# A change to a kernel

A Trainium2 kernel in Tile. Each change is traced through the code before it is run; then its result is given, and at the end why.

## The inputs

From the reference program:

~~~python
D_MODEL = 1024
BATCH = 1
SEQ = 256
DEPTH = 2
GRID_W = 64
CTX_LEN = 256
CHUNK = 128
GM_WIDTH = D_MODEL
GM_GROUPS = 8
GM_GROUP_DIM = GM_WIDTH // GM_GROUPS
DA_HEADS = 8
DA_HEAD_DIM = 64
DA_V_DIM = 2 * DA_HEAD_DIM
DA_QK_WIDTH = DA_HEADS * 2 * DA_HEAD_DIM
DA_V_WIDTH = DA_HEADS * DA_V_DIM
ATTN_BLOCK = 128
ROPE_BASE = 10000.0
RW_HEAD = 64
RW_WIDTH = D_MODEL
RW_HEADS = RW_WIDTH // RW_HEAD
DECAY_LORA = 64
AAA_LORA = 64
GATE_LORA = 160
N_BRANCH = 3
D_FF = ((8 * D_MODEL + 3 * 256 - 1) // (3 * 256)) * 256
RMS_EPS = 1e-6
GN_EPS = 64e-5
GM_COLS = 2 * GM_WIDTH
DA_COLS = 2 * DA_QK_WIDTH + DA_V_WIDTH
RW_COLS = 3 * RW_WIDTH + 2 * DECAY_LORA + 2 * AAA_LORA + GATE_LORA
GATE_COLS = N_BRANCH * D_MODEL
P_TOTAL = GM_COLS + DA_COLS + RW_COLS + GATE_COLS
P_SPLITS = [GM_COLS, GM_COLS + DA_COLS, GM_COLS + DA_COLS + RW_COLS]
kernel_name = 'hybrid_gmlp_diffattn_rwkv7_dit_block'
~~~

The reference program's inputs, by name, type and shape:

~~~text
x: float32 [1, 256, 1024]
c: float32 [1, 1024]
ctx: float32 [1, 256, 1024]
c_ctx: float32 [1024]
ada_w: float32 [2, 1024, 6144]
ada_b: float32 [2, 6144]
norm1_g: float32 [2, 1024]
norm2_g: float32 [2, 1024]
w_in: float32 [2, 1024, 11680]
gm_v_g: float32 [2, 1024]
gm_ws: float32 [2, 8, 128, 128]
gm_bs: float32 [2, 8, 128]
da_q_g: float32 [2, 64]
da_k_g: float32 [2, 64]
da_lambda: float32 [2, 4, 64]
da_subln_g: float32 [2, 128]
rw_mu: float32 [2, 3488]
rw_w0: float32 [2, 2, 1024]
rw_w2: float32 [2, 2, 64, 1024]
rw_a0: float32 [2, 2, 1024]
rw_a2: float32 [2, 2, 64, 1024]
rw_g2: float32 [2, 160, 1024]
rw_kk: float32 [2, 1024]
rw_ka: float32 [2, 1024]
rw_rk: float32 [2, 16, 64]
rw_ln_w: float32 [2, 1024]
rw_ln_b: float32 [2, 1024]
w_br_a: float32 [2, 1024, 1024]
w_br_b: float32 [2, 1024, 1024]
w_br_c: float32 [2, 1024, 1024]
w_o: float32 [2, 1024, 1024]
ffn_wi: float32 [2, 1024, 5632]
ffn_wo: float32 [2, 2816, 1024]
~~~

## The kernel

This version passes the check below. Parts that the changes do not touch are left out, as marked.

~~~python
import math
from contextlib import ExitStack
import numpy as np
import concourse.bass as bass
import concourse.tile as tile
from concourse import mybir
from concourse._compat import with_exitstack
F32 = mybir.dt.float32
F32R = mybir.dt.float32r
AF = mybir.ActivationFunctionType
ALU = mybir.AluOpType
AX = mybir.AxisListType
PSUM = bass.MemoryType.PSUM
DRAM = bass.MemoryType.DRAM
DEPTH = 2
D = 1024
KT = 8
DFF = 2816
FT = 22
CH = 32
NCH = 8
RMS_EPS = 1e-6
GN_EPS = 64e-5
# ... lines 24 to 27 left out
NV = 171
C_ID, C_BO, C_MG, C_MN, C_ML, C_RS = 0, 128, 256, 384, 448, 480
NC_ = 744
def pair_cols(p):
    return [RW0 + 128 * p, RW0 + 1024 + 128 * p, RW0 + 2048 + 128 * p]
# ... lines 33 to 106 left out
def pack_lora(i):
    res = np.zeros((DEPTH, 8, 128, 512), np.float32)
    for l in range(DEPTH):
        for p in range(8):
            s = slice(p * 128, p * 128 + 128)
            res[l, p, :, 0:128] = i["rw_w2"][l][:, :, s].reshape(128, 128)
            res[l, p, :, 128:256] = i["rw_a2"][l][:, :, s].reshape(128, 128)
            res[l, p, :, 256:384] = i["rw_g2"][l][:128, s]
            res[l, p, :32, 384:512] = i["rw_g2"][l][128:, s]
    return res
# ... lines 117 to 122 left out
    slot, s = rr // 32, rr % 32
# ... lines 124 to 136 left out
def rope_tables():
    n = 256
    row = (np.arange(n) // 64).astype(np.float32)
    colp = (np.arange(n) % 64).astype(np.float32)
    inv = (np.float32(10000.0) ** (-np.arange(0, 32, 2, dtype=np.float32) / np.float32(32))).astype(np.float32)
    ang = np.concatenate([row[:, None] * inv, colp[:, None] * inv], -1).astype(np.float32)
    ang = np.concatenate([ang, ang], -1)
    cos, sin = np.cos(ang).T.astype(np.float32), np.sin(ang).T.astype(np.float32)
    sg = np.where(np.arange(64) < 32, -1.0, 1.0).astype(np.float32)[:, None]
    sin = sin * sg
    return np.ascontiguousarray(np.concatenate([np.concatenate([cos, cos], 0), np.concatenate([sin, sin], 0)], 1))
def rev(ap):
    return ap[:, ::-1]
def v8(ap):
    return ap.rearrange("p (j i) -> p j i", i=32)
class Kern:
    def __init__(self, ctx, tc, a, npg=67, dbg=None, stop=None):
        self.tc, self.nc, self.a = tc, tc.nc, a
        self.dbg = dbg or {}
        self.stop = stop
        self.sb = ctx.enter_context(tc.tile_pool(name="sb", bufs=1))
        self.ps = ctx.enter_context(tc.tile_pool(name="ps", bufs=1, space=PSUM))
        self.dr = ctx.enter_context(tc.tile_pool(name="dr", bufs=1, space=DRAM))
        self.npg = npg
        self.n = 0
        self.nhp = 16
        self.wi_ = 0
        self.plan = [u for l in range(DEPTH) for u in plan(l)]
        self.raw, self.hl = {}, {}
        self.dma_i, self.spl_i = 0, 0
        self.use = 0
    def nm(self, s):
        self.n += 1
        return f"{s}_{self.n}"
    def pg(self, s, dt=F32, shape=(128, 512)):
        return self.sb.tile(list(shape), dt, tag="pg", name=self.nm(s), bufs=self.npg)
    def hp(self, s, w=256):
        return self.sb.tile([128, w], F32, tag="hp", name=self.nm(s), bufs=self.nhp)
    def ct(self, s, shape, dt=F32):
        return self.sb.tile(list(shape), dt, tag=s, name=s)
    def sm(self, s, w=8):
        return self.sb.tile([128, w], F32, tag="sm", name=self.nm(s), bufs=24)
    def bank(self, tag, bufs, s, shape=(128, 512)):
        return self.ps.tile(list(shape), F32, tag=tag, name=self.nm(s), bufs=bufs)
    def mm_(self, s="mm"):
        return self.bank("mm", 2, s)
    def rs_(self, s="rs", shape=(128, 512)):
        return self.bank("rs", 2, s, shape)
    def at_(self, s="at", shape=(128, 512)):
        return self.bank("at", 2, s, shape)
    def act(self, out, in_, f=AF.Identity, bias=0.0, scale=1.0, **k):
        return self.nc.scalar.activation(out=out, in_=in_, func=f, bias=bias, scale=scale, **k)
    def tt(self, out, a, b, op=ALU.mult):
        return self.nc.vector.tensor_tensor(out, a, b, op=op)
    def ts(self, out, a, s1, s2=None, op0=ALU.mult, op1=None, eng=None):
        e = eng or self.nc.vector
        if s2 is None:
            return e.tensor_scalar(out, a, s1, None, op0=op0)
        return e.tensor_scalar(out, a, s1, s2, op0=op0, op1=op1)
    def stt(self, out, a, s, b, op0=ALU.mult, op1=ALU.mult):
        return self.nc.vector.scalar_tensor_tensor(out=out, in0=a, scalar=s, in1=b, op0=op0, op1=op1)
    def mm(self, out, lhsT, rhs, start=True, stop=True):
        return self.nc.tensor.matmul(out, lhsT, rhs, start=start, stop=stop)
    def dump(self, name, ap):
        if name in self.dbg:
            self.nc.sync.dma_start(out=self.dbg[name], in_=ap)
    def _dma(self, upto):
        while self.dma_i <= min(upto, len(self.plan) - 1):
            i = self.dma_i
            t = self.sb.tile([128, 1024], F32, tag="wr", name=self.nm("wr"), bufs=2)
            self.nc.sync.dma_start(out=t, in_=self.a["W"][i])
            self.raw[i] = t
            self.dma_i += 1
    def _split(self, upto):
        while self.spl_i <= min(upto, len(self.plan) - 1):
            i = self.spl_i
            self._dma(i + 1)
            if self.plan[i][0] != "ada":
                r = self.raw.pop(i)
                hi = self.sb.tile([128, 1024], F32R, tag="wh", name=self.nm("wh"), bufs=2)
                lo = self.sb.tile([128, 1024], F32R, tag="wl", name=self.nm("wl"), bufs=2)
                self.act(hi, r)
                e = self.nc.gpsimd if i % 3 == 2 else self.nc.vector
                e.tensor_tensor(lo, r, hi.bitcast(F32), op=ALU.subtract)
                self.hl[i] = (hi, lo)
            self.spl_i += 1
    def wget(self, *key):
        i = self.wi_
        assert self.plan[i] == key, (self.plan[i], key)
        self.wi_ += 1
        self._dma(i + 1)
        self._split(i + 1)
        if key[0] == "ada":
            return self.raw.pop(i)
        return self.hl.pop(i)
    def split(self, src, nm, n0=0, n1=512, eng=None):
        hi, lo = self.pg(nm + "h", F32R), self.pg(nm + "l", F32R)
        self.act(hi[:, n0:n1], src)
        (eng or self.nc.vector).tensor_tensor(lo[:, n0:n1], src, hi[:, n0:n1].bitcast(F32), op=ALU.subtract)
        return hi, lo
    def fm(self, key, rhs, n0, n1, box):
        hi, lo = self.wget(*key)
        ps = self.mm_()
        for k in range(8):
            h, w = hi[:, k * 128:k * 128 + 128], lo[:, k * 128:k * 128 + 128]
            xh, xl = rhs[k][0][:, n0:n1], rhs[k][1][:, n0:n1]
            self.mm(ps[:, n0:n1], h, xh, k == 0, False)
            self.mm(ps[:, n0:n1], h, xl, False, False)
            self.mm(ps[:, n0:n1], w, xh, False, k == 7)
            if k == 3:
                yield 1.3 * (n1 - n0) * 5
        box.append(ps)
    def tm(self, key, rhs, nch, box):
        banks = [self.mm_() for _ in range(nch // 2)]
        for h in range(2):
            hi, lo = self.wget(*key, h)
            for c in range(nch):
                o = banks[c // 2][:, (c % 2) * 256:(c % 2) * 256 + 256]
                for k in range(4):
                    xh, xl = (t[:, c * 128:c * 128 + 128] for t in rhs[h * 4 + k])
                    wh, wl = hi[:, k * 256:k * 256 + 256], lo[:, k * 256:k * 256 + 256]
                    st = h == 0 and k == 0 and c % 2 == 0
                    self.nc.tensor.matmul(o, xh, wh, start=st, stop=False, skip_group_check=True)
                    self.nc.tensor.matmul(o, xh, wl, start=False, stop=False, skip_group_check=True)
                    self.nc.tensor.matmul(o, xl, wh, start=False, stop=h == 1 and k == 3, skip_group_check=True)
                yield 1300
        box.append(banks)
    def rsqrt(self, out, v, w, tag):
        y0, y2 = self.hp(tag + "y0", w) if w <= 256 else self.pg(tag + "y0"), self.hp(tag + "y2", w) if w <= 256 else self.pg(tag + "y2")
        y0, y2 = y0[:, :w], y2[:, :w]
        self.act(y0, v, AF.Abs_reciprocal_sqrt)
        self.act(y2, y0, AF.Square)
        self.stt(y2, y2, -0.5, v)
        self.stt(out, y2, 1.5, y0, ALU.add, ALU.mult)
    def norm(self, l, which, x, n, h_out):
        A, B = self.nA[which], self.nB[which]
        ps = self.rs_("nrm")
# ... lines 274 to 281 left out
        for k in range(8):
            xr = self.pg("xr")
            self.tt(xr[:, :n], x[k][:, :n], r[:, :n])
            for s in range(n // 256):
                c = slice(s * 256, s * 256 + 256)
                self.ts(xr[:, c], xr[:, c], A[:, s, k:k + 1], B[:, s, k:k + 1], ALU.mult, ALU.add)
            h_out.append(self.split(xr[:, :n], "h", 0, n))
            yield 0
    def ada_round(self, l, r):
        nc = self.nc
        ps = self.at_("ada")
        for k in range(8):
            u = [self.wget("ada", l, r, k, g) for g in range(2)]
            for g in range(4):
                self.mm(ps[32 * g:32 * g + 32, :], self.sil[:, k, :], u[g // 2][:, (g % 2) * 512:(g % 2) * 512 + 512], k == 0, k == 7)
            yield 800
        t = self.pg("adat")
        self.act(t, ps)
        yield 0
        pt = self.at_("adaT", (128, 4, 128))
        for cc in range(4):
            nc.tensor.transpose(pt[:, cc, :], t[:, cc * 128:cc * 128 + 128], self.ident)
        yield 400
        for v in range(2):
            o = self.mod[l][:, v, r * 16:r * 16 + 16].rearrange("p (g c) -> p g c", c=4)
            i = pt.rearrange("p c (g m) -> p g c m", m=32)[:, :, :, v]
            b = self.vec[l][:, V_ADAB + r * 16:V_ADAB + r * 16 + 16].rearrange("p (g c) -> p g c", c=4)
            self.tt(o, i, b, ALU.add)
        if r == 0:
            self.coef(l, 0, 8, 0, V_N1)
        if r == 1:
            for v in range(2):
                self.ts(self.gh[l][:, 0, v, :], self.mod[l][:, v, 16:24], 0.5)
        if r == 2:
            self.coef(l, 1, 32, 24, V_N2)
            for v in range(2):
                self.ts(self.gh[l][:, 1, v, :], self.mod[l][:, v, 40:48], 0.5)
        yield 0
    def coef(self, l, which, sc, sh, vg):
        for v in range(2):
            self.stt(self.cA[l][:, which, v, :], self.mod[l][:, v, sc:sc + 8], 1.0, self.vec[l][:, vg:vg + 8], ALU.add, ALU.mult)
            self.nc.vector.tensor_copy(self.cB[l][:, which, v, :], self.mod[l][:, v, sh:sh + 8])
    def setup(self):
# ... lines 325 to 365 left out
        self.xsT = [self.dr.tile([16, 128, 32], F32, name=f"xsT{i}", tag=f"xsT{i}") for i in range(2)]
        self.xs = [self.dr.tile([16, 128, 32], F32, name=f"xs{i}", tag=f"xs{i}") for i in range(2)]
        self.ns = [self.dr.tile([16, 128, 32], F32, name=f"ns{i}", tag=f"ns{i}") for i in range(2)]
        for t in self.xsT + self.xs:
            nc.sync.dma_start(out=t.rearrange("j p t -> p j t"), in_=z.rearrange("p (j t) -> p j t", t=32))
        d = lambda n, s: self.dr.tile(s, F32, name=n, tag=n)
        self.d_u, self.d_gv = d("d_u", [8, 128, 512]), d("d_gv", [4, 128, 1024])
        self.d_q, self.d_k, self.d_v = d("d_q", [8, 128, 512]), d("d_k", [8, 128, 512]), d("d_v", [4, 128, 1024])
        self.d_g, self.d_c = d("d_g", [24, 128, 512]), d("d_c", [8, 128, 512])
        self.d_x = d("d_x", [8, 128, 512])
# ... lines 376 to 378 left out
    def shift(self, ps, l, m, n, z):
        d = self.der[l]
        self.act(z[:, :n], ps[:, :n], scale=d[:, m:m + 1])
        pd = self.pad[self.padi % 2]
        self.padi += 1
        g = n // 256
        self.act(pd[:, :g, 1:257], ps[:, :n].rearrange("p (g i) -> p g i", i=256), scale=d[:, 28 + m:29 + m])
        z3 = z[:, :n].rearrange("p (g i) -> p g i", i=256)
        self.tt(z3, z3, pd[:, :g, 0:256], ALU.add)
        self.tt(z3, z3, pd[:, :g, 2:258], ALU.add)
# ... lines 389 to 391 left out
        for i, nm in enumerate(("w", "a", "g", "g2")):
# ... lines 393 to 425 left out
        ps = self.rs_("gg")
# ... lines 427 to 437 left out
        yield 1300
    def pair_colsg(self, l, h, p):
        for i, c in enumerate(pair_cols(p)):
            n = 512 if i or l < DEPTH - 1 else 256
            box = []
            yield from self.fm(("win", l, c), h, 0, n, box)
            t = self.pg("z" + "rkv"[i])
            self.shift(box[0], l, i * 8 + p, n, t)
            self.nc.sync.dma_start(out=self.d_z[p, i][:, :n], in_=t[:, :n])
            yield 2600
        self.z.add(p)
    def prep(self, l, g, seg, out):
        nc = self.nc
# ... lines 451 to 455 left out
        st = {"T": {}, "KBT": {}, "l": l, "g": g, "seg": seg, "full": full}
        while not all(p in self.z and p in self.zp for p in pairs):
            yield "wait"
        zs, kks = [], []
        for p in pairs:
            zt = [self.hp("z" + "rkv"[i]) if i or full else None for i in range(3)]
            for i in range(3):
                if zt[i] is not None:
                    nc.sync.dma_start(out=zt[i], in_=self.d_z[p, i][:, sl])
            zs.append(zt)
        raw, sq, ps = self.pg("kraw"), self.pg("ksq"), self.rs_("kss")
# ... lines 467 to 485 left out
        for q, p in enumerate(pairs):
# ... lines 487 to 503 left out
            for d in range(2):
# ... lines 505 to 509 left out
                cs, E, Ei = (self.sb.tile([128, 264], F32, tag="ep", name=self.nm("ep"), bufs=6) for _ in range(3))
# ... lines 511 to 515 left out
                nc.gpsimd.tensor_copy(st["Pt"][:, (d * 2 + q) * 8:(d * 2 + q) * 8 + 8], E3[:, :, 32])
# ... lines 517 to 521 left out
                KB = self.pg("KB", shape=(128, 8, 2, 32))
                self.tt(KB[:, :, sK, :], v8(kd), Ei3[:, :, 1:33])
                self.stt(KB[:, :, sB, :], v8(kb), 0.5, Ei3[:, :, 1:33])
                T = [self.pg("T", shape=(128, 2, 4, 64)) for _ in range(2)]
# ... lines 526 to 535 left out
                for j in range(8):
                    self.mm(ps[64:128, j, :w], KB[0:64, j, :, :].rearrange("p s i -> p (s i)"), T[j // 4][0:64, 0, j % 4, :w])
                    self.mm(ps[0:64, j, :w], KB[64:128, j, :, :].rearrange("p s i -> p (s i)"), T[j // 4][64:128, 1, j % 4, :w])
                yield 1
                mg = self.cst[:, C_MG + 64 * d:C_MG + 64 * d + w]
                for hf in range(2):
                    js = slice(4 * hf, 4 * hf + 4)
                    self.tt(T[hf][64:128, 0, :, :w], ps[64:128, js, :w], mg[64:128].unsqueeze(1).to_broadcast([64, 4, w]))
                    self.tt(T[hf][0:64, 1, :, :w], ps[0:64, js, :w], mg[0:64].unsqueeze(1).to_broadcast([64, 4, w]))
                N = self.hp("N")
                mn = self.cst[:, C_MN + 32 * d:C_MN + 32 * d + 32]
                self.tt(v8(N), ps[:, :, 0:32], mn.unsqueeze(1).to_broadcast([128, 8, 32]))
                for h in range(2):
                    uq = 3 - (h * 2 + d)
                    nc.sync.dma_start(out=self.ns[q][0:8, 32 * uq:32 * uq + 32, :].rearrange("j p t -> p j t"), in_=v8(N)[32 * uq:32 * uq + 32])
                st["Nt"][q, d] = N
                st["T"][q, d] = T
                pk = self.rs_("pk", (128, 4, 128))
                kbf = KB.rearrange("p j s i -> p (j s i)")
                for m in range(4):
                    nc.tensor.transpose(pk[:, m, :], kbf[:, m * 128:m * 128 + 128], self.ident)
                yield 1
                kt = self.pg("KBT", shape=(128, 4, 2, 64))
                self.act(kt[64:128, :, 1, :], pk[64:128, :, 0:64])
                self.act(kt[64:128, :, 0, :], pk[0:64, :, 0:64])
# ... lines 561 to 564 left out
            if full:
# ... lines 566 to 568 left out
                self.stt(t2, zr, v_[:, V_RK + p:V_RK + p + 1], s)
                ps = self.rs_("bs")
                self.mm(ps[:, 0:256], self.bones, t2)
                yield 1
                self.tt(st["bon"][:, q * 256:q * 256 + 256], ps[:, 0:256], zv)
        L = self.sb.tile([128, 16, 16], F32, tag="L", name=self.nm("L"), bufs=1)
# ... lines 575 to 580 left out
        W = self.lw
        for s in range(14, -1, -1):
            n = 15 - s
            tmp = self.sb.tile([128, 16, 16], F32, tag="ltmp", name=self.nm("ltmp"), bufs=1)
            self.tt(tmp[:, :n, :n], W[:, s + 1:, s + 1:].rearrange("p t c -> p c t"), L[:, s, s + 1:].unsqueeze(1).to_broadcast([128, n, n]))
            nc.vector.tensor_reduce(out=W[:, s, s + 1:], in_=tmp[:, :n, :n], op=ALU.add, axis=AX.X)
            if s % 5 == 0:
                yield 1
        Wt = self.sb.tile([128, 16, 16], F32, tag="Wt", name=self.nm("Wt"), bufs=1)
        self.nc.vector.tensor_copy(Wt, W.rearrange("p a b -> p b a"))
        for src, dst in ((W, self.xsT), (Wt, self.xs)):
            for q in range(2):
                for b in range(2):
                    o = dst[q][0:8].rearrange("j (u r) t -> (j u) r t", r=32)
                    nc.sync.dma_start(out=o[:, 16 * b:16 * b + 16, 16 * b:16 * b + 16], in_=src[q * 64 + b * 32:q * 64 + b * 32 + 32])
        X16T, X16 = self.pg("X16T", shape=(128, 2, 8, 32)), self.pg("X16", shape=(128, 2, 8, 32))
        for q in range(2):
            nc.sync.dma_start(out=X16T[:, q], in_=self.xsT[q][0:8].rearrange("j p t -> p j t"))
            nc.sync.dma_start(out=X16[:, q], in_=self.xs[q][0:8].rearrange("j p t -> p j t"))
        for _ in range(3):
            yield 1
        ps = self.rs_("lv", (128, 2, 8, 32))
        for q in range(2):
            for j in range(8):
                for uq in range(4):
                    r = slice(32 * uq, 32 * uq + 32)
                    d = (3 - uq) % 2
                    self.mm(ps[r, q, j, :], v8(st["Nt"][q, d])[r, j, :], X16[r, q, j, :])
        yield 1
        Wp = self.pg("Wp", shape=(128, 16, 32))
        ml = self.cst[:, C_ML:C_ML + 32].unsqueeze(1).to_broadcast([128, 16, 32])
        self.tt(Wp, ps.rearrange("p q j t -> p (q j) t"), ml)
        yield 1
        ps = self.rs_("lv2", (128, 2, 8, 32))
# ... lines 615 to 623 left out
    def put_v(self, st, j, dst):
        hf, c = divmod(j, 4)
        for hd in range(4):
            h, d = divmod(hd, 2)
            vq = 32 * ((3 - hd) ^ 1)
            self.nc.gpsimd.tensor_copy(dst[vq:vq + 32, hd, :, :], st["V"][d][32 * c:32 * c + 32, :, hf, h, :])
    def chain(self, st, Sn):
# ... lines 631 to 633 left out
        Pt = st["Pt"].rearrange("p (d q j) -> p d q j", d=2, q=2)
        last = st["seg"] == 0
        yy = None
        for j in range(8):
# ... lines 638 to 647 left out
            for q in range(2):
                for hd in range(4):
                    h, d = divmod(hd, 2)
                    r = slice(32 * (3 - hd), 32 * (3 - hd) + 32)
                    self.mm(zc[r, q, :], T[q, d][j // 4][:, h, j % 4, 0:32], cur[:, hd, q, :])
            yield 1
            Z = self.sb.tile([128, 2, 64], F32, tag="Z", name=self.nm("Z"), bufs=2)
            self.nc.vector.tensor_copy(Z, zc)
            yield 1
            for q in range(2):
                for hd in range(4):
                    r = slice(32 * (3 - hd), 32 * (3 - hd) + 32)
                    self.mm(uc[r, q, :], XT[r, q, j, :], Z[r, q, :])
            yield 1
            for hd in range(4):
                r = slice(32 * (3 - hd), 32 * (3 - hd) + 32)
                if hd % 2:
                    self.act(cur[r, hd, :, :], uc[r])
                else:
                    self.nc.vector.tensor_copy(cur[r, hd, :, :], uc[r])
            yield 1
            if not (last and j == 7):
                for q in range(2):
                    for d in range(2):
                        for h in range(2):
                            o, r = slice(64 * h, 64 * h + 64), slice(64 - 64 * h, 128 - 64 * h)
                            self.mm(sc[o, d, q, :], KBT[q, d][r, j // 2, j % 2, :], cur[r, h * 2 + d, q, :])
            if full:
                if j % 4 == 0:
                    yy = self.bank("yy", 1, "yy", (128, 2, 2, 128))
                for q in range(2):
                    for d in range(2):
                        for h in range(2):
                            o = slice(64 * h, 64 * h + 64)
                            self.mm(yy[o, d, q, (j % 4) * 32:(j % 4) * 32 + 32], cur[:, h * 2 + d, q, :], T[q, d][j // 4][:, h, j % 4, 32:64])
            yield 1
            if not (last and j == 7):
                tmp = self.sb.tile([128, 2, 2, 64], F32, tag="stmp", name=self.nm("stmp"), bufs=2)
                self.tt(tmp, sc, Sn[0], ALU.add)
                for h in range(2):
                    r = slice(64 * h, 64 * h + 64)
                    pb = Pt[r, :, :, j].unsqueeze(3).to_broadcast([64, 2, 2, 64])
                    self.tt(nxt[r, 2 * h:2 * h + 2, :, :], tmp[r], pb)
                Sx = self.sb.tile([128, 2, 2, 64], F32, tag="Sn", name=self.nm("Sn"), bufs=2)
                nc.gpsimd.tensor_tensor(Sx, tmp, Pt[:, :, :, j].unsqueeze(3).to_broadcast([128, 2, 2, 64]), op=ALU.mult)
                Sn[0] = Sx
                yield 1
            if full and j % 4 == 3:
                y = st["y"].rearrange("p (q t) -> p q t", q=2)
                if j == 3:
                    self.act(y[:, :, 0:128], yy[:, 0])
                    self.act(y[:, :, 128:256], yy[:, 1, :, ::-1])
                else:
                    self.tt(y[:, :, 128:256], y[:, :, 128:256], yy[:, 0], ALU.add)
                    self.tt(y[:, :, 0:128], y[:, :, 0:128], yy[:, 1, :, ::-1], ALU.add)
                yield 1
    def rw_out(self, st):
        l, g, seg = st["l"], st["g"], st["seg"]
        v_ = self.vec[l]
        sl = slice(seg * 256, seg * 256 + 256)
        y, bon = st["y"], st["bon"]
        ps = self.rs_("gm")
        self.mm(ps, self.bones, y)
        yield 1
        dv = self.pg("gd")
        self.stt(dv, ps, -1.0 / 64, y, ALU.mult, ALU.add)
        sq = self.pg("gsq")
        self.act(sq, dv, AF.Square)
        yield 1
        ps = self.rs_("gv")
        self.mm(ps, self.bones, sq)
        yield 1
        v = self.pg("gvv")
        self.ts(v, ps, 1.0 / 64, GN_EPS, ALU.mult, ALU.add)
        r = self.pg("gr")
        self.rsqrt(r, v, 512, "gn")
        self.tt(dv, dv, r)
        yield 1
        for q in range(2):
            p = 2 * g + q
            c = slice(q * 256, q * 256 + 256)
            o = self.hp("gl")
            self.nc.sync.dma_start(out=o, in_=self.d_gl[p][:, sl])
            self.ts(dv[:, c], dv[:, c], v_[:, V_LNW + p:V_LNW + p + 1], v_[:, V_LNB + p:V_LNB + p + 1], ALU.mult, ALU.add)
            yield 1
            self.tt(dv[:, c], dv[:, c], bon[:, c], ALU.add)
            self.tt(dv[:, c], dv[:, c], o)
            self.nc.sync.dma_start(out=self.d_c[p][:, sl], in_=dv[:, c])
        yield 1
    def rwkv(self, l):
        ready = []
# ... lines 739 to 741 left out
        def preps():
            for i, (g, s) in enumerate(seq):
                while i > done[0] + 1:
                    yield "wait"
                yield from self.prep(l, g, s, ready)
                if s == 0:
                    self.prepped.append(g)
        def chains():
            Sn = [None]
            for i, (g, s) in enumerate(seq):
                while len(ready) <= i:
                    yield "wait"
                if s == 1:
                    Sn[0] = self.sb.tile([128, 2, 2, 64], F32, tag="Sn", name=self.nm("Sn"), bufs=2)
                    self.nc.gpsimd.memset(Sn[0], 0.0)
                    for h in range(2):
                        self.nc.gpsimd.memset(self.svu[self.si % 3][64 * h:64 * h + 64, 2 * h:2 * h + 2, :, :], 0.0)
                yield from self.chain(ready[i], Sn)
                if ready[i]["full"]:
                    outq.append(ready[i])
                done[0] += 1
        def outs():
            n = 8 if l < DEPTH - 1 else 4
            for i in range(n):
                while not outq:
                    yield "wait"
                yield from self.rw_out(outq.pop(0))
        return [chains(), preps(), outs()]
    def other_cols(self, l, h):
        n = 512 if l < DEPTH - 1 else 256
        nc = self.nc
        def fm(c, n_, dst, gate=False):
            box = []
            yield from self.fm(("win", l, c), h, 0, n_, box)
            t = self.pg("ev")
            if gate:
                self.act(t[:, :n_], box[0][:, :n_], AF.Tanh, scale=0.5)
            else:
                self.act(t[:, :n_], box[0][:, :n_])
            nc.sync.dma_start(out=dst[:, :n_], in_=t[:, :n_])
            yield 1300
        def tm(c, n_, dst, g):
            box = []
            yield from self.tm(("wtm", l, c), h, n_ // 128, box)
            for i, b in enumerate(box[0]):
                t = self.pg("evt", shape=(128, 2, 256))
                self.act(t, b.rearrange("p (c n) -> p c n", c=2))
                nc.sync.dma_start(out=dst[2 * i:2 * i + 2, :, g * 256:g * 256 + 256].rearrange("c p n -> p c n"), in_=t)
            yield 100
        for j in range(8):
            yield from fm(GM0 + 128 * j, n, self.d_u[j])
        for g in range(4):
            yield from tm(GM0 + 1024 + 256 * g, n, self.d_gv, g)
        for j in range(8):
            yield from fm(DA0 + 128 * j, n, self.d_q[j])
            yield from fm(DA0 + 1024 + 128 * j, 512, self.d_k[j])
        for g in range(4):
            yield from tm(DA0 + 2048 + 256 * g, 512, self.d_v, g)
        for j in range(24):
            yield from fm(GT0 + 128 * j, n, self.d_g[j], True)
    def gmlp(self, l, ah):
        nc = self.nc
        n = 512 if l < DEPTH - 1 else 256
        nch = n // 128
        ws = [self.pg("ws"), self.pg("ws")]
        bs = [self.pg("bs"), self.pg("bs")]
        vg = [self.pg("vg"), self.pg("vg")]
        for i in range(2):
            nc.sync.dma_start(out=ws[i], in_=self.a["WS"][l][:, i * 512:i * 512 + 512])
            nc.sync.dma_start(out=bs[i], in_=self.a["BS"][l, i * 512:i * 512 + 512].partition_broadcast(128))
            nc.sync.dma_start(out=vg[i], in_=self.a["VG"][l, i * 512:i * 512 + 512].partition_broadcast(128))
        vt = []
        u = []
        for j in range(8):
            t = self.pg("u")
            nc.sync.dma_start(out=t[:, :n], in_=self.d_u[j][:, :n])
            u.append(t)
        sums = self.sm("gs")
        for c in range(nch):
            ts_ = [self.pg("gv"), self.pg("gv")]
            for i in range(2):
                nc.sync.dma_start(out=ts_[i], in_=self.d_gv[c][:, i * 512:i * 512 + 512])
                self.act(ts_[i], ts_[i], AF.Gelu)
                sq = self.pg("gsq")
                self.act(sq, ts_[i], AF.Square, accum_out=sums[:, 2 * c + i:2 * c + i + 1])
            vt.append(ts_)
        for j in range(8):
            self.act(u[j][:, :n], u[j][:, :n], AF.Gelu)
        yield 1
        v = self.sm("gsv")
        s2 = sums.rearrange("p (c i) -> p c i", i=2)
        self.tt(v[:, 0:nch], s2[:, 0:nch, 0], s2[:, 0:nch, 1], ALU.add)
        self.ts(v[:, 0:nch], v[:, 0:nch], 1.0 / D, RMS_EPS, ALU.mult, ALU.add)
        r = self.sm("gr")
        self.rsqrt(r[:, 0:nch], v[:, 0:nch], nch, "g")
        for c in range(nch):
            for i in range(2):
                self.stt(vt[c][i], vt[c][i], r[:, c:c + 1], vg[i])
        yield 1
        for g in range(8):
            ps = self.at_("gf")
            for c in range(nch):
                self.mm(ps[:, c * 128:c * 128 + 128], vt[c][g // 4][:, (g % 4) * 128:(g % 4) * 128 + 128], ws[g // 4][:, (g % 4) * 128:(g % 4) * 128 + 128])
            f = self.pg("f")
            f3 = f[:, :n].rearrange("p (c t) -> p c t", t=128)
            self.tt(f3, ps[:, :n].rearrange("p (c t) -> p c t", t=128), bs[g // 4][:, (g % 4) * 128:(g % 4) * 128 + 128].unsqueeze(1).to_broadcast([128, nch, 128]), ALU.add)
            self.tt(f[:, :n], f[:, :n], u[g][:, :n])
            if f"a{l}" in self.dbg:
                nc.sync.dma_start(out=self.dbg[f"a{l}"][g][:, :n], in_=f[:, :n])
            ah.append(self.split(f[:, :n], "a", 0, n))
            yield 872
    def attn(self, l, bh):
        nc = self.nc
        full = l < DEPTH - 1
        nq = 512 if full else 256
        v_ = self.vec[l]
        lam_init = 0.8 - 0.6 * math.exp(-0.3 * l)
        cs = self.pg("rope")
        nc.sync.dma_start(out=cs, in_=self.a["RO"])
        cos, sin = cs[:, 0:256], cs[:, 256:512]
        pr, nl = self.sm("lam"), self.sm("nlam")
        lam = v_[:, V_LAM:V_LAM + 4]
        self.tt(pr[:, 0:1], lam[:, 0:1], lam[:, 1:2])
        self.tt(pr[:, 1:2], lam[:, 2:3], lam[:, 3:4])
        ps = self.at_("lam")
# ... lines 867 to 869 left out
        sg = self.sm("sg")
        self.ts(sg[:, 0:1], v_[:, V_SUB:V_SUB + 1], 1.0 - lam_init)
        qk = {}
        for hd in range(8):
            for nm, src, n, gcol in (("q", self.d_q, nq, V_QG), ("k", self.d_k, 512, V_KG)):
                t = self.pg(nm)
                nc.sync.dma_start(out=t[:, :n], in_=src[hd][:, :n])
                sq = self.pg("qsq")
                self.act(sq[:, :n], t[:, :n], AF.Square)
                ps = self.at_("qss")
                self.mm(ps[:, :n], self.bones, sq[:, :n])
                yield 858
                v = self.pg("qv")
                self.ts(v[:, :n], ps[:, :n], 1.0 / 64, RMS_EPS, ALU.mult, ALU.add)
                self.rsqrt(sq[:, :n], v[:, :n], n, "q")
                self.stt(t[:, :n], t[:, :n], v_[:, gcol:gcol + 1], sq[:, :n])
# ... lines 886 to 890 left out
                self.tt(t[:, 0:256], t[:, 0:256], rt, ALU.add)
                qk[nm, hd] = t
                yield 0
        ob = []
        for hd in range(8):
            q, k = qk["q", hd], qk["k", hd]
            v = self.pg("v", shape=(128, 4, 128))
            nc.sync.dma_start(out=v, in_=self.d_v[:, :, hd * 128:hd * 128 + 128].rearrange("c p n -> p c n"))
            o = self.pg("o")
            for s in range(nq // 256):
                k0 = 0 if s == 0 else 256
                nk = 512 - k0
                nkt = nk // 128
                pdT = [self.pg("pdT") for _ in range(nkt // 2)]
                for qc in range(2):
                    t0 = s * 256 + qc * 128
                    pp, rr = [], []
                    for c in range(2):
# ... lines 909 to 912 left out
                        mx, p = self.sm("mx"), self.pg("p")
                        nc.vector.tensor_reduce(out=mx[:, 0:1], in_=ps[:, :nk], op=ALU.max, axis=AX.X)
                        self.ts(mx[:, 1:2], mx[:, 0:1], -0.125)
                        self.act(p[:, :nk], ps[:, :nk], AF.Exp, scale=0.125, bias=mx[:, 1:2], accum_out=mx[:, 2:3])
# ... lines 917 to 934 left out
        for hd in range(8):
# ... lines 936 to 940 left out
            yield 858
            self.ts(v[:, :nq], ps[:, :nq], 1.0 / 128, RMS_EPS, ALU.mult, ALU.add)
            self.rsqrt(sq[:, :nq], v[:, :nq], nq, "o")
            self.stt(o[:, :nq], o[:, :nq], sg[:, 0:1], sq[:, :nq])
            if f"b{l}" in self.dbg:
                nc.sync.dma_start(out=self.dbg[f"b{l}"][hd][:, :nq], in_=o[:, :nq])
            bh.append(self.split(o[:, :nq], "b", 0, nq))
            yield 0
    def branch(self, l, b, rhs, m):
        n = 512 if l < DEPTH - 1 else 256
        for j in range(8):
            gt = self.pg("gt")
            self.nc.sync.dma_start(out=gt[:, :n], in_=self.d_g["abc".index(b) * 8 + j][:, :n])
            box = []
            yield from self.fm(("br" + b, l, j), rhs, 0, n, box)
            if b == "a":
                t = self.pg("m")
                self.stt(t[:, :n], gt[:, :n], 1.0, box[0][:, :n], ALU.add, ALU.mult)
                m.append(t)
            else:
                self.stt(gt[:, :n], gt[:, :n], 1.0, box[0][:, :n], ALU.add, ALU.mult)
                self.tt(m[j][:, :n], m[j][:, :n], gt[:, :n], ALU.add)
            yield 1300
    def run(self, gen):
        for _ in gen:
            pass
    def merge(self, main, sides, gap):
        acc = 0.0
        sides = list(sides)
        for cost in main:
            acc += gap if cost == "wait" else cost
            while acc >= gap and sides:
                acc -= gap
# ... lines 974 to 985 left out
    def layer(self, l, x):
# ... lines 987 to 1008 left out
        def main():
            yield from self.lora_cols(l, h)
            for p in range(8):
                yield from self.lora_prod(l, p)
                yield from self.pair_colsg(l, h, p)
            self.zl = None
            yield from self.other_cols(l, h)
        self.merge(main(), self.rwkv(l), 2000)
        if self.stop == f"rw{l}":
            for j in range(8):
                nc.sync.dma_start(out=self.dbg[f"c{l}"][j][:, :n], in_=self.d_c[j][:, :n])
            return None
        h = None
        self.zl = self.svu = None
        def adas():
            yield from self.ada_round(l, 1)
            yield from self.ada_round(l, 2)
        self.run(adas())
        m, ah, bh = [], [], []
        self.run(self.gmlp(l, ah))
        self.run(self.branch(l, "a", ah, m))
        ah = None
        self.run(self.attn(l, bh))
        self.run(self.branch(l, "b", bh, m))
        bh = None
        c = []
        for j in range(8):
            t = self.pg("c")
            nc.sync.dma_start(out=t[:, :n], in_=self.d_c[j][:, :n])
            if f"c{l}" in self.dbg:
                nc.sync.dma_start(out=self.dbg[f"c{l}"][j][:, :n], in_=t[:, :n])
            c.append(self.split(t[:, :n], "c", 0, n))
        self.run(self.branch(l, "c", c, m))
        c = None
        ms = [self.split(m[j][:, :n], "m", 0, n) for j in range(8)]
        m = None
        xn = []
        for j in range(8):
            t = self.pg("x")
            nc.sync.dma_start(out=t[:, :n], in_=(self.a["X"][j] if l == 0 else self.d_x[j])[:, :n])
            xn.append(t)
        def resid(w, j, ps, xs):
            for s in range(n // 256):
                c_ = slice(s * 256, s * 256 + 256)
                self.stt(xs[j][:, c_], ps[:, c_], self.gh[l][:, w, s, j:j + 1], xs[j][:, c_], ALU.mult, ALU.add)
        def wo():
            for j in range(8):
                box = []
                yield from self.fm(("wo", l, j), ms, 0, n, box)
                resid(0, j, box[0], xn)
        self.run(wo())
        ms = None
        if f"x1_{l}" in self.dbg:
            for j in range(8):
                nc.sync.dma_start(out=self.dbg[f"x1_{l}"][j][:, :n], in_=xn[j][:, :n])
        h2, ff = [], []
        for j in range(8):
            nc.sync.dma_start(out=self.d_x[j][:, :n], in_=xn[j][:, :n])
        self.run(self.norm(l, 1, xn, n, h2))
        xn = None
        def ffn_in():
            for j in range(FT):
                b1, b2 = [], []
                yield from self.fm(("wi", l, j), h2, 0, n, b1)
                t = self.pg("ft")
                self.act(t[:, :n], b1[0][:, :n], AF.Tanh, scale=0.5)
                self.stt(t[:, :n], t[:, :n], 1.0, b1[0][:, :n], ALU.add, ALU.mult)
                yield from self.fm(("wi", l, FT + j), h2, 0, n, b2)
                self.tt(t[:, :n], t[:, :n], b2[0][:, :n])
                ff.append(self.split(t[:, :n], "ff", 0, n))
        self.run(ffn_in())
        h2 = None
        if full:
            self.run(self.ada_round(l + 1, 0))
        blocks = []
        u = 0
        xo = []
        for j in range(8):
            t = self.pg("x")
            nc.sync.dma_start(out=t[:, :n], in_=self.d_x[j][:, :n])
            xo.append(t)
            ps = self.mm_("fo")
            for k in range(FT):
                if not blocks:
                    hi, lo = self.wget("fo", l, u)
                    u += 1
                    blocks = [(hi[:, i * 128:i * 128 + 128], lo[:, i * 128:i * 128 + 128]) for i in range(8)]
                bh_, bl_ = blocks.pop(0)
                xh, xl = ff[k][0][:, :n], ff[k][1][:, :n]
# ... lines 1098 to 1119 left out
def host_arrays(i):
    i = {k: np.asarray(v) for k, v in i.items()}
    x = np.concatenate([i["x"][0], i["ctx"][0]], 0).T.reshape(8, 128, 512)
    cv = np.concatenate([i["c"][0].reshape(8, 128).T, i["c_ctx"].reshape(8, 128).T], 1)
    ws = i["gm_ws"].transpose(0, 3, 1, 2).reshape(DEPTH, 128, 1024)
    arr = {
        "W": pack_weights(i), "V": pack_vectors(i), "LO": pack_lora(i), "C": constants(), "RO": rope_tables(),
        "X": x, "cv": cv, "WS": ws, "BS": i["gm_bs"].reshape(DEPTH, 1024), "VG": i["gm_v_g"].reshape(DEPTH, 1024),
    }
    return {k: np.ascontiguousarray(v, dtype=np.float32) for k, v in arr.items()}
@with_exitstack
def build(ctx: ExitStack, tc, a, **k):
    Kern(ctx, tc, a, **k).build()
def kernel(**inputs):
    import concourse.bacc as _bacc
    from concourse.bass_utils import run_bass_kernel_spmd as _run
    nc = _bacc.Bacc("TRN2", target_bir_lowering=False, num_devices=1)
    arrays = host_arrays(inputs)
    a = {k: nc.dram_tensor(k, v.shape, mybir.dt.from_np(v.dtype), kind="ExternalInput").ap() for k, v in arrays.items()}
    a["OUT"] = nc.dram_tensor("OUT", (8, 128, 256), F32, kind="ExternalOutput").ap()
    with tile.TileContext(nc) as tc:
        build(tc, a)
    r = _run(nc, [arrays], core_ids=[0])
    o = np.asarray(r.results[0]["OUT"])
    return np.ascontiguousarray(o.reshape(1024, 256).T).reshape(1, 256, 1024)
~~~

## The check

Each version is built for the chip and then run in the instruction-level simulator with its race detector on. The run must end, and the outputs must be finite and agree with the reference within bounds. A version can fail by a data race, a semaphore race, a deadlock, NaN or inf, wrong values, a read of memory that it has not written, or a refusal by the build. The simulator fills memory that was never written with NaN and refuses most reads of bytes that still belong to an earlier tile. Tile gives a tile its slot at its first write; tiles of one tag take their slots in the order in which the code first writes them, while other ready work may be reordered; a deadlock over slots is found when the kernel is built.

## Change 1, to the kernel above

~~~diff
--- before.py
+++ after.py
@@ -150,14 +150,14 @@
 def v8(ap):
     return ap.rearrange("p (j i) -> p j i", i=32)
 class Kern:
-    def __init__(self, ctx, tc, a, npg=67, dbg=None, stop=None):
+    def __init__(self, ctx, tc, a, npg=47, dbg=None, stop=None):
         self.tc, self.nc, self.a = tc, tc.nc, a
         self.dbg = dbg or {}
         self.stop = stop
         self.sb = ctx.enter_context(tc.tile_pool(name="sb", bufs=1))
         self.ps = ctx.enter_context(tc.tile_pool(name="ps", bufs=1, space=PSUM))
         self.dr = ctx.enter_context(tc.tile_pool(name="dr", bufs=1, space=DRAM))
-        self.npg = npg
+        self.bufs = {"pg": npg, "ph": 16, "pe": 3}
         self.n = 0
         self.nhp = 16
         self.wi_ = 0
@@ -168,8 +168,8 @@
     def nm(self, s):
         self.n += 1
         return f"{s}_{self.n}"
-    def pg(self, s, dt=F32, shape=(128, 512)):
-        return self.sb.tile(list(shape), dt, tag="pg", name=self.nm(s), bufs=self.npg)
+    def pg(self, s, dt=F32, shape=(128, 512), tag="pg"):
+        return self.sb.tile(list(shape), dt, tag=tag, name=self.nm(s), bufs=self.bufs[tag])
     def hp(self, s, w=256):
         return self.sb.tile([128, w], F32, tag="hp", name=self.nm(s), bufs=self.nhp)
     def ct(self, s, shape, dt=F32):
@@ -200,6 +200,9 @@
     def dump(self, name, ap):
         if name in self.dbg:
             self.nc.sync.dma_start(out=self.dbg[name], in_=ap)
+    def gload(self, **k):
+        with self.tc.issue_after(self.gate.ins):
+            return self.nc.sync.dma_start(**k)
     def _dma(self, upto):
         while self.dma_i <= min(upto, len(self.plan) - 1):
             i = self.dma_i
@@ -230,7 +233,8 @@
             return self.raw.pop(i)
         return self.hl.pop(i)
     def split(self, src, nm, n0=0, n1=512, eng=None):
-        hi, lo = self.pg(nm + "h", F32R), self.pg(nm + "l", F32R)
+        tag = "ph" if nm in ("h", "a", "b", "c", "m") else "pg"
+        hi, lo = self.pg(nm + "h", F32R, tag=tag), self.pg(nm + "l", F32R, tag=tag)
         self.act(hi[:, n0:n1], src)
         (eng or self.nc.vector).tensor_tensor(lo[:, n0:n1], src, hi[:, n0:n1].bitcast(F32), op=ALU.subtract)
         return hi, lo
@@ -441,7 +445,7 @@
             n = 512 if i or l < DEPTH - 1 else 256
             box = []
             yield from self.fm(("win", l, c), h, 0, n, box)
-            t = self.pg("z" + "rkv"[i])
+            t = self.pg("z" + "rkv"[i], tag="pe")
             self.shift(box[0], l, i * 8 + p, n, t)
             self.nc.sync.dma_start(out=self.d_z[p, i][:, :n], in_=t[:, :n])
             yield 2600
@@ -551,7 +555,9 @@
                 st["Nt"][q, d] = N
                 st["T"][q, d] = T
                 pk = self.rs_("pk", (128, 4, 128))
-                kbf = KB.rearrange("p j s i -> p (j s i)")
+                KP = self.pg("KP", shape=(128, 8, 64))
+                nc.gpsimd.tensor_tensor(KP, KB.rearrange("p j s i -> p j (s i)"), E3[:, :, 32:33].to_broadcast([128, 8, 64]), op=ALU.mult)
+                kbf = KP.rearrange("p j i -> p (j i)")
                 for m in range(4):
                     nc.tensor.transpose(pk[:, m, :], kbf[:, m * 128:m * 128 + 128], self.ident)
                 yield 1
@@ -596,7 +602,7 @@
         X16T, X16 = self.pg("X16T", shape=(128, 2, 8, 32)), self.pg("X16", shape=(128, 2, 8, 32))
         for q in range(2):
             nc.sync.dma_start(out=X16T[:, q], in_=self.xsT[q][0:8].rearrange("j p t -> p j t"))
-            nc.sync.dma_start(out=X16[:, q], in_=self.xs[q][0:8].rearrange("j p t -> p j t"))
+            self.rw_last = self.nc.sync.dma_start(out=X16[:, q], in_=self.xs[q][0:8].rearrange("j p t -> p j t"))
         for _ in range(3):
             yield 1
         ps = self.rs_("lv", (128, 2, 8, 32))
@@ -661,10 +667,7 @@
             yield 1
             for hd in range(4):
                 r = slice(32 * (3 - hd), 32 * (3 - hd) + 32)
-                if hd % 2:
-                    self.act(cur[r, hd, :, :], uc[r])
-                else:
-                    self.nc.vector.tensor_copy(cur[r, hd, :, :], uc[r])
+                self.nc.vector.tensor_copy(cur[r, hd, :, :], uc[r])
             yield 1
             if not (last and j == 7):
                 for q in range(2):
@@ -682,14 +685,13 @@
                             self.mm(yy[o, d, q, (j % 4) * 32:(j % 4) * 32 + 32], cur[:, h * 2 + d, q, :], T[q, d][j // 4][:, h, j % 4, 32:64])
             yield 1
             if not (last and j == 7):
-                tmp = self.sb.tile([128, 2, 2, 64], F32, tag="stmp", name=self.nm("stmp"), bufs=2)
-                self.tt(tmp, sc, Sn[0], ALU.add)
+                sp = self.sb.tile([128, 2, 2, 64], F32, tag="sp", name=self.nm("sp"), bufs=2)
+                nc.gpsimd.tensor_tensor(sp, Sn[0], Pt[:, :, :, j].unsqueeze(3).to_broadcast([128, 2, 2, 64]), op=ALU.mult)
                 for h in range(2):
                     r = slice(64 * h, 64 * h + 64)
-                    pb = Pt[r, :, :, j].unsqueeze(3).to_broadcast([64, 2, 2, 64])
-                    self.tt(nxt[r, 2 * h:2 * h + 2, :, :], tmp[r], pb)
+                    self.tt(nxt[r, 2 * h:2 * h + 2, :, :], sc[r], sp[r], ALU.add)
                 Sx = self.sb.tile([128, 2, 2, 64], F32, tag="Sn", name=self.nm("Sn"), bufs=2)
-                nc.gpsimd.tensor_tensor(Sx, tmp, Pt[:, :, :, j].unsqueeze(3).to_broadcast([128, 2, 2, 64]), op=ALU.mult)
+                self.tt(Sx, sc, sp, ALU.add)
                 Sn[0] = Sx
                 yield 1
             if full and j % 4 == 3:
@@ -701,6 +703,14 @@
                     self.tt(y[:, :, 128:256], y[:, :, 128:256], yy[:, 0], ALU.add)
                     self.tt(y[:, :, 0:128], y[:, :, 0:128], yy[:, 1, :, ::-1], ALU.add)
                 yield 1
+    def hi(self, gen, off=20000):
+        while True:
+            try:
+                with self.tc.high_priority(offset=off):
+                    v = next(gen)
+            except StopIteration:
+                return
+            yield v
     def rw_out(self, st):
         l, g, seg = st["l"], st["g"], st["seg"]
         v_ = self.vec[l]
@@ -756,7 +766,7 @@
                     self.nc.gpsimd.memset(Sn[0], 0.0)
                     for h in range(2):
                         self.nc.gpsimd.memset(self.svu[self.si % 3][64 * h:64 * h + 64, 2 * h:2 * h + 2, :, :], 0.0)
-                yield from self.chain(ready[i], Sn)
+                yield from self.hi(self.chain(ready[i], Sn))
                 if ready[i]["full"]:
                     outq.append(ready[i])
                 done[0] += 1
@@ -773,7 +783,7 @@
         def fm(c, n_, dst, gate=False):
             box = []
             yield from self.fm(("win", l, c), h, 0, n_, box)
-            t = self.pg("ev")
+            t = self.pg("ev", tag="pe")
             if gate:
                 self.act(t[:, :n_], box[0][:, :n_], AF.Tanh, scale=0.5)
             else:
@@ -784,7 +794,7 @@
             box = []
             yield from self.tm(("wtm", l, c), h, n_ // 128, box)
             for i, b in enumerate(box[0]):
-                t = self.pg("evt", shape=(128, 2, 256))
+                t = self.pg("evt", shape=(128, 2, 256), tag="pe")
                 self.act(t, b.rearrange("p (c n) -> p c n", c=2))
                 nc.sync.dma_start(out=dst[2 * i:2 * i + 2, :, g * 256:g * 256 + 256].rearrange("c p n -> p c n"), in_=t)
             yield 100
@@ -807,20 +817,20 @@
         bs = [self.pg("bs"), self.pg("bs")]
         vg = [self.pg("vg"), self.pg("vg")]
         for i in range(2):
-            nc.sync.dma_start(out=ws[i], in_=self.a["WS"][l][:, i * 512:i * 512 + 512])
-            nc.sync.dma_start(out=bs[i], in_=self.a["BS"][l, i * 512:i * 512 + 512].partition_broadcast(128))
-            nc.sync.dma_start(out=vg[i], in_=self.a["VG"][l, i * 512:i * 512 + 512].partition_broadcast(128))
+            self.gload(out=ws[i], in_=self.a["WS"][l][:, i * 512:i * 512 + 512])
+            self.gload(out=bs[i], in_=self.a["BS"][l, i * 512:i * 512 + 512].partition_broadcast(128))
+            self.gload(out=vg[i], in_=self.a["VG"][l, i * 512:i * 512 + 512].partition_broadcast(128))
         vt = []
         u = []
         for j in range(8):
             t = self.pg("u")
-            nc.sync.dma_start(out=t[:, :n], in_=self.d_u[j][:, :n])
+            self.gload(out=t[:, :n], in_=self.d_u[j][:, :n])
             u.append(t)
         sums = self.sm("gs")
         for c in range(nch):
             ts_ = [self.pg("gv"), self.pg("gv")]
             for i in range(2):
-                nc.sync.dma_start(out=ts_[i], in_=self.d_gv[c][:, i * 512:i * 512 + 512])
+                self.gload(out=ts_[i], in_=self.d_gv[c][:, i * 512:i * 512 + 512])
                 self.act(ts_[i], ts_[i], AF.Gelu)
                 sq = self.pg("gsq")
                 self.act(sq, ts_[i], AF.Square, accum_out=sums[:, 2 * c + i:2 * c + i + 1])
@@ -857,7 +867,7 @@
         v_ = self.vec[l]
         lam_init = 0.8 - 0.6 * math.exp(-0.3 * l)
         cs = self.pg("rope")
-        nc.sync.dma_start(out=cs, in_=self.a["RO"])
+        self.gload(out=cs, in_=self.a["RO"])
         cos, sin = cs[:, 0:256], cs[:, 256:512]
         pr, nl = self.sm("lam"), self.sm("nlam")
         lam = v_[:, V_LAM:V_LAM + 4]
@@ -873,7 +883,7 @@
         for hd in range(8):
             for nm, src, n, gcol in (("q", self.d_q, nq, V_QG), ("k", self.d_k, 512, V_KG)):
                 t = self.pg(nm)
-                nc.sync.dma_start(out=t[:, :n], in_=src[hd][:, :n])
+                self.gload(out=t[:, :n], in_=src[hd][:, :n])
                 sq = self.pg("qsq")
                 self.act(sq[:, :n], t[:, :n], AF.Square)
                 ps = self.at_("qss")
@@ -895,7 +905,7 @@
         for hd in range(8):
             q, k = qk["q", hd], qk["k", hd]
             v = self.pg("v", shape=(128, 4, 128))
-            nc.sync.dma_start(out=v, in_=self.d_v[:, :, hd * 128:hd * 128 + 128].rearrange("c p n -> p c n"))
+            self.gload(out=v, in_=self.d_v[:, :, hd * 128:hd * 128 + 128].rearrange("c p n -> p c n"))
             o = self.pg("o")
             for s in range(nq // 256):
                 k0 = 0 if s == 0 else 256
@@ -950,7 +960,7 @@
         n = 512 if l < DEPTH - 1 else 256
         for j in range(8):
             gt = self.pg("gt")
-            self.nc.sync.dma_start(out=gt[:, :n], in_=self.d_g["abc".index(b) * 8 + j][:, :n])
+            self.gload(out=gt[:, :n], in_=self.d_g["abc".index(b) * 8 + j][:, :n])
             box = []
             yield from self.fm(("br" + b, l, j), rhs, 0, n, box)
             if b == "a":
@@ -1025,6 +1035,7 @@
             yield from self.ada_round(l, 2)
         self.run(adas())
         m, ah, bh = [], [], []
+        self.gate = self.rw_last
         self.run(self.gmlp(l, ah))
         self.run(self.branch(l, "a", ah, m))
         ah = None
@@ -1034,7 +1045,7 @@
         c = []
         for j in range(8):
             t = self.pg("c")
-            nc.sync.dma_start(out=t[:, :n], in_=self.d_c[j][:, :n])
+            self.gload(out=t[:, :n], in_=self.d_c[j][:, :n])
             if f"c{l}" in self.dbg:
                 nc.sync.dma_start(out=self.dbg[f"c{l}"][j][:, :n], in_=t[:, :n])
             c.append(self.split(t[:, :n], "c", 0, n))
@@ -1045,7 +1056,7 @@
         xn = []
         for j in range(8):
             t = self.pg("x")
-            nc.sync.dma_start(out=t[:, :n], in_=(self.a["X"][j] if l == 0 else self.d_x[j])[:, :n])
+            self.gload(out=t[:, :n], in_=(self.a["X"][j] if l == 0 else self.d_x[j])[:, :n])
             xn.append(t)
         def resid(w, j, ps, xs):
             for s in range(n // 256):
~~~

### Trace

1. The diff, hunk by hunk.
- `__init__`: `npg` 67 becomes 47; `self.bufs = {"pg": npg, "ph": 16, "pe": 3}` replaces `self.npg`.
- `pg`: takes a tag.
- `gload`: new; a sync DMA under `issue_after(self.gate.ins)`.
- `split`: names h, a, b, c, m go to tag ph; every other name, ff among them, stays in pg.
- `pair_colsg`, `other_cols`: z, ev, evt move to tag pe.
- `prep`: new tile KP in pg, a GpSimd product; the transposes read KP; `rw_last` keeps the X16 load.
- `chain`: all four cur copies go to VectorE; `stmp` goes, `sp` arrives (2 slots); nxt and Sx become sums.
- `hi`: wraps the chain in `high_priority`.
- gmlp, attn, branch and layer: loads go through `gload`; `self.gate = self.rw_last` is set before gmlp.

2. Space. The old paged total was 67 tiles of 2 KiB; the new one is 47 + 16 + 3 = 66. `stmp` and `sp` are both [128,2,2,64] F32 with two slots. The total falls by 2 KiB, so room is not in question.

3. Does moving the decay into KP keep the recurrence? Old: `tmp = sc + Sn`, then `tmp * Pt`. New: `sp = Sn * Pt[..j]`, and sc is built from KP = KB times `E3[:, :, 32:33]`. Pt was filled by `tensor_copy(st["Pt"][...(d * 2 + q) * 8...], E3[:, :, 32])`, so the factor is the same for each channel, d, q and j. KB has channels on partitions, j next, then (s i) of 64; the factor varies with channel and j only. After the transposes, free columns are channels and become output partitions of sc. P(S + K) = PS + PK holds. The score matmuls still read unscaled `KB[0:64, j...]`. For j=0 Sn is the memset zero; for j=7 of segment 0 both branches are skipped, as before.

4. Shapes and engines. `KB.rearrange("p j s i -> p j (s i)")` is [128,8,64], as is KP; `kbf` is [128,512] and the four slices m cover it. GpSimd reads KB, E3, Sn and Pt and writes KP and sp, all SBUF. Sx reads sc from PSUM and is moved to VectorE, which the Trainium skill's PSUM page requires, since GpSimd cannot touch PSUM. Each new VectorE sum has one PSUM input, and that page's limit is one.

5. Is `nxt[r, 2 * h:2 * h + 2, :, :]` matched to `sc[r] + sp[r]`? For h=0, r=0:64, hd 0 and 1 are d 0 and 1; for h=1, r=64:128, hd 2 and 3. sc is written as `sc[o, d, q, :]`. The indices agree. All new dependencies are on tiles, so Tile orders them, including GpSimd against VectorE on sp and Sn.

6. E is an `ep` tile: three per d, six slots. KP reads it inside the same d pass. No circle arises: a write of pass d+2 that takes E's slot waits for KP, whose inputs are all earlier.

7. `gload`: the gate is the last X16 load of the layer's preps. gmlp runs after `self.merge(main(), self.rwkv(l), 2000)`, so `rw_last` exists for l=0 and is renewed for l=1. Every gated load is later in the code, and the target is on the same sync engine; an edge from earlier to later adds no cycle alone. `high_priority` is not defined in what is printed; its behaviour is not guessed at.

8. ph: h takes 8 x 2 = 16 tiles, exactly the slots. ah is written after `other_cols` has been traced; bh after branch a; c after branch b; ms after branch c; h2 after wo. Each set of 16 has its readers ahead in code order, so slots free in turn. pe: each z, ev or evt is filled, stored and dropped; three slots delay but do not lock.

9. pg with 47 slots in the rwkv phase. Per stage: eight T, four KBT, one solution tile or more, y and bon; two stages overlap, plus transients with KP. Parts of `prep` and `rwkv` are left out, so this total cannot be formed. The old budget, with 16 for h and a few for z and ev, was near 48, so it is about level.

10. pg in attn: m 8, qk 16, rope 1, ob up to 8, v, pdT 2, p tiles; about 40 at most. It fits, as far as the lines show.

11. pg in the feed-forward. `ff.append(self.split(t[:, :n], "ff", 0, n))`: "ff" is not in the ph tuple, so 22 x 2 = 44 tiles stay in pg. First trip: 1 ft + 2. Last trip j=21: 42 + ft + 2 = 45 of 47. It fits. `adat` then takes one: 45, and is released.

12. The output loop. For j in 0..7, `t = self.pg("x")` is loaded and `xo.append(t)`; every j reads all of ff, since `for k in range(FT)` uses `ff[k]`. So all 44 ff tiles stay live until j=7. j=0, 1, 2 take slots 45, 46, 47. At j=3 a fourth x tile wants a slot. Is one free? Only if one of xo[0..2] has been released. Formerly 44 + 8 = 52 fitted in 67.

13. Who reads xo last? `resid` adds in place. The lines after 1098 are left out, so the last reader is not printed. What is printed: `layer(self, l, x)` takes x as tiles; norm reads `x[k][:, :n]`; the stop path has `return None`, so the layer's normal exit gives a value; the list is named xo and is collected for all eight j. That fits returning xo as layer 1's x. Then xo[0..2] are released only after layer 1's norm, which follows layer 0's j=7 matmuls in data. The load for j=3 waits for ff or xo; ff waits for j=7, which comes after j=3 in the tag's order. That is a closed circle.

14. Counter-case: layer 1 reloads x from `d_x` (later xn does, by `self.d_x[j]`), so that xo[j] is stored and freed per j. Then three slots suffice. The printed lines do not exclude it.

15. Weighing. Arithmetic, operand rules and order of the chain close. Nothing points to stale data or a race. The one place where demand passes the new count is pg in the output loop of layer 0: 44 + 8 = 52 against 47. It is expected that the build finds a slot deadlock there, certain on every schedule if xo feeds layer 1, with the unseen end of `layer` as the remaining doubt.

Verdict before the run: it deadlocks (chance of passing: 42 in 100).

### Result

The version deadlocked.

~~~text
DeadlockException: Deadlock detected!
Tile x_2978_16932 (needed by I-16933, InstDMACopy from kernel.py::1099) is waiting for a slot of tag 'pg' of pool 'sb' (bufs=47); all of that tag's slots are held by ffh_2693_15113, ffh_2704_15183, ffh_2715_15253, ffh_2726_15323, ffh_2737_15393, ffh_2748_15463, ffh_2759_15533, ffh_2770_15603, ffh_2781_15673, ffh_2792_15743, ffh_2803_15813, ffh_2814_15883, ffh_2825_15953, ffh_2836_16023, ffh_2847_16093, ffh_2858_16163, ffh_2869_16233, ffh_2880_16303, ffh_2891_16373, ffh_2902_16443, ffh_2913_16513, ffh_2922_16579, ffl_2694_15114, ffl_2705_15184, ffl_2716_15254, ffl_2727_15324, ffl_2738_15394, ff [cut]
Tile wh_3000_17115 (needed by I-17117, InstActivation from kernel.py::188) is waiting for a slot of tag 'wh' of pool 'sb' (bufs=2); all of that tag's slots are held by wh_2992_17050, wh_2995_17080.
Tile wr_3002_17143 (needed by I-17144, InstDMACopy from kernel.py::210) is waiting for a slot of tag 'wr' of pool 'sb' (bufs=2); all of that tag's slots are held by wr_2994_17078, wr_2999_17113.
Tile fo_2998_17106 (needed by I-17107, InstMatmult from kernel.py::199) is waiting for a slot of tag 'mm' of pool 'ps' (bufs=2); all of that tag's slots are held by fo_2979_16934, fo_2987_17017.
If the tiles on a line above must be live at the same time, raise bufs= for their tag or give some of them another tag.
  line 1151, in kernel: with tile.TileContext(nc) as tc:
~~~

## Trying a fix

Step 12 found this fault: `x_2978` is the x tile refused in the output loop, and the `ffh` and `ffl` tiles lead the holders of `bufs=47` (list cut). The eight xo tiles need slots outside pg; the 16 ph slots are free after `h2`.

~~~diff
--- before.py
+++ after.py
@@ -1096,5 +1096,5 @@
         xo = []
         for j in range(8):
-            t = self.pg("x")
+            t = self.pg("x", tag="ph")
             nc.sync.dma_start(out=t[:, :n], in_=self.d_x[j][:, :n])
             xo.append(t)
~~~

pg then carries the 44 ff tiles with three slots over, and xo takes 8 of ph's 16, with no added space. If xo feeds layer 1, its norm releases one x per two new h tiles, so ph peaks at 8 + 8 = 16 after k=7. The risk is a left-out later reader of x, or a fault in layer 1 or in the values that the deadlock hid. Passing is the likelier outcome. Chance of passing: 82 in 100.

The patched version passed the check.

The run confirms that xo in ph clears the circle and that the rest builds and checks out; it was not run on a chip. It cures the fault. The forecast's "8 + 8 = 16 after k=7" is misworded: by the printed loop the sixteen are then all h tiles. That xo feeds layer 1's norm stays a guess at left-out lines. Given up: an x load must now wait for h2 slots.

## Why change 1 failed

All ff tiles are read by every pass of the output loop, so none leaves pg before j=7, and a slot that the loop gathers meanwhile must come on top of them. 44 + 8 = 52 was covered by the 67 slots of the old `npg`; 47 does not cover it. By the time the loop's loads are needed, h2 has had its last reader, so the tag ph that the change itself added has the room.

On a chip. The build stops while the instructions are being ordered, so no program exists and nothing reaches a chip.

The trace in hindsight. The forecast was right. Steps 11 and 12 decided it. Step 13 closes the circle by the wrong link: the matmuls of j=7 write an `fo` bank, not a pg tile, so "the tag's order" of pg does not hold them back. The message shows the link in the tag mm: `fo_2979`, the bank named right after `x_2978` and so of the same pass, and `fo_2987` hold both slots, and `fo_2998` waits, so the later passes that would free ff cannot start. Step 3's "For j=0 Sn is the memset zero" holds for segment 1 only: `chains` clears `Sn[0]` under `if s == 1`, and segment 0 starts from the state that segment 1 left. The identity P(S + K) = PS + PK holds for either start. The result settles the doubt of step 14, "Then three slots suffice": the x tiles were not freed one by one. Step 13 rested on left-out lines for the last reader of xo, and the runs do not name that reader. Step 9's "about level" was a guess, and step 7 left `high_priority` open; the message reports neither as a cause, and the patched version passes with both as they were. Step 8's ph count of 16 for h stands. Step 11's peak of 45 counts one ft; the total still fits 47.

To carry over. When a tag's slot count is cut and some users are moved to a new tag, recount, phase by phase, the tiles that stay in the old tag and live to the end of a loop, plus the tiles that loop itself gathers.
